# A change to a kernel

A Trainium2 kernel in raw Bass. Each change is traced through the code before it is run; then its result is given, and at the end why.

## The inputs

From the reference program:

~~~python
D_MODEL = 1024
BATCH = 1
SEQ = 256
DEPTH = 2
CHUNK = 64
D_MIX = D_MODEL
D_LRU = D_MIX // 2
LRU_BLOCKS = 8
LRU_BLOCK = D_LRU // LRU_BLOCKS
CONV_WIDTH = 4
LRU_C = 8.0
D_ATTN = D_MIX - D_LRU
HEAD_DIM = 64
N_Q_HEADS = D_ATTN // HEAD_DIM
N_KV_HEADS = 2
Q_PER_KV = N_Q_HEADS // N_KV_HEADS
D_KV = N_KV_HEADS * HEAD_DIM
WINDOW = 128
WINDOW_CHUNKS = WINDOW // CHUNK
BAND = WINDOW_CHUNKS * CHUNK
ROT_DIM = HEAD_DIM // 4
ROPE_THETA = 500000.0
MASK_VALUE = -1e30
OFF_GATE = D_LRU
OFF_Q = 2 * D_LRU
OFF_K = OFF_Q + D_ATTN
OFF_V = OFF_K + D_KV
D_IN = OFF_V + D_KV
D_FF = 2816
N_EXPERTS = 8
TOP_K = 2
D_FF_EXPERT = 2816
MOE_BLOCK = 256
N_DENSE = (DEPTH + 1) // 2
N_MOE = DEPTH // 2
DEEPNORM_ALPHA = (2 * DEPTH) ** 0.25
DEEPNORM_BETA = (8 * DEPTH) ** -0.25
LN_EPS = 1e-5
kernel_name = 'hybrid_rglru_swa_moe_deepnorm'
F32 = jnp.float32
~~~

The reference program's inputs, by name, type and shape:

~~~text
x: float32 [1, 256, 1024]
ln1_g: float32 [2, 1024]
ln1_b: float32 [2, 1024]
w_in: float32 [2, 1024, 1792]
conv_w: float32 [2, 4, 512]
conv_b: float32 [2, 512]
lru_wa: float32 [2, 8, 64, 64]
lru_ba: float32 [2, 512]
lru_wx: float32 [2, 8, 64, 64]
lru_bx: float32 [2, 512]
lru_lambda: float32 [2, 512]
attn_sink: float32 [2, 8]
w_out: float32 [2, 1024, 1024]
ln2_g: float32 [2, 1024]
ln2_b: float32 [2, 1024]
ffn_w_gate: float32 [1, 1024, 2816]
ffn_w_up: float32 [1, 1024, 2816]
ffn_w_down: float32 [1, 2816, 1024]
router_w: float32 [1, 1024, 8]
router_b: float32 [1, 8]
exp_w_gate: float32 [1, 8, 1024, 2816]
exp_w_up: float32 [1, 8, 1024, 2816]
exp_w_down: float32 [1, 8, 2816, 1024]
~~~

## The kernel

This version passes the check below. Parts that the changes do not touch are left out, as marked.

~~~python
from contextlib import ExitStack
import numpy as np
import concourse.bass as bass
from concourse import mybir
F32 = mybir.dt.float32
F32R = mybir.dt.float32r
I32 = mybir.dt.int32
U32 = mybir.dt.uint32
ALU = mybir.AluOpType
ACT = mybir.ActivationFunctionType
AX = mybir.AxisListType.X
P = 128
T = 256
NT = T // P
D = 1024
KT = D // P
DEPTH = 2
DLRU = 512
CT = DLRU // P
TAPS = 4
HD = 64
NH = 8
NKV = 2
CH = 64
ROT = 16
F = 2816
FC = 256
NCH = F // FC
NE = 8
ALPHA = float((2 * DEPTH) ** 0.25)
EPS = 1e-5
BIG = 1.0e6
PW = 2048
RING = 11
SPLIT = 3
HW = PW // 2
MIXP = 11
FFP = 3 * NCH
STREAM = 2 * MIXP + FFP
NPIECE = STREAM + NE * FFP
FFORDER = [("A", 0), ("B", 0)]
# ... lines 42 to 44 left out
STEP = {kc: i for i, kc in enumerate(FFORDER)}
H_AT = {STEP[("B", c)] + 1: c for c in range(NCH)}
T_AFTER = {(STEP[("A", 1)] if c == 0 else STEP[("D", c - 1)]): c for c in range(NCH - 1)}
HT_AT = {i + 1: c for i, c in T_AFTER.items()}
T_MID = STEP[("D", NCH - 2)]
SCAT_AFTER = {3: 0, 9: 1}
ACC_AT = {4: (0, 0), 7: (0, 1), 10: (1, 0), 13: (1, 1)}
ST_AFTER = 10
ST_AT = 11
S_AT = 14
GATHER_AFTER = {17: 0, 20: 1}
XG_AT = FFP - 1
WARM = {"start": 8, "mixer": 2, "dense": 12, "last_mixer": 18, "rank": 10, "slots": 10}
POOL_PIECES = (MIXP + 1, MIXP + FFP + 1)
CHANW = TAPS * CT + 4 * CT
PARW = CHANW + 2 * NH
class Steps:
    def __init__(self, eng, sem):
        self.eng, self.sem, self.base, self.k = eng, sem, 0, 0
    def link(self, ins):
        self.mark(ins)
        self.settle()
    def mark(self, ins):
        self.k += 1
        ins.then_inc(self.sem, 1)
    def settle(self):
        self.eng.wait_ge(self.sem, self.base + self.k)
def build(nc, W, x_d, par_d, wbd_d, gb_d, cst_d, rt_d, out_d):
    with ExitStack() as ctx:
        def sb(name, shape, dt=F32):
            return ctx.enter_context(nc.sbuf_tensor(name, shape, dt))
        def sem(name):
            return ctx.enter_context(nc.semaphore(name))
        raw = sb("raw", [P, RING, PW])
# ... lines 79 to 81 left out
        ah = sb("ah", [P, KT * T], F32R)
        al = sb("al", [P, KT * T], F32R)
        hth = sb("hth", [P, NT, FC], F32R)
        htl = sb("htl", [P, NT, FC], F32R)
        ident = sb("ident", [P, P])
        par = sb("par", [P, DEPTH, PARW])
        cs = sb("cs", [P, NT, 2, ROT])
        nsp = sb("nsp", [P, 5, DEPTH, CT])
        sm = sb("sm", [P, 4, 16])
        bnst = sb("bnst", [P, NT, 2, 6])
        mv = sb("mv", [P, NT, 2])
        rstd = sb("rstd", [P, NT])
        njob_i = sb("njob_i", [P, 1], I32)
        junk = sb("junk", [P, 8])
        with nc.sbuf_tensor("scr", [P, 10384], F32) as scr:
            pass
        rtab = sb("rtab", [P, 3 * P + KT * NE + NE])
        msc = sb("msc", [P, 224])
        S = sb("S", [P, NT, P], F32R)
        ST = sb("ST", [P, NT, P], F32R)
# ... lines 102 to 105 left out
        acc = sb("acc", [P, NT, D])
        yl = sb("yl", [P, D], F32R)
        xTh = ah[:, :].rearrange("p (k t) -> p k t", k=KT)
        xTl = al[:, :].rearrange("p (k t) -> p k t", k=KT)
        xgh = ah[:, 0:KT * P].rearrange("p (k s) -> p k s", k=KT)
        xgl = al[:, 0:KT * P].rearrange("p (k s) -> p k s", k=KT)
        def region(first, n, pat=None, **kw):
            r = scr[:, first:first + n]
            return r.rearrange(pat, **kw) if pat else r
# ... lines 115 to 138 left out
        rw2 = hth[:, 0, 0:KT * 2 * NE].rearrange("p (k a e) -> p k a e", k=KT, a=2)
        def small(first, n, pat=None, **kw):
            r = msc[:, first:first + n]
            return r.rearrange(pat, **kw) if pat else r
        lgs = he
# ... lines 144 to 150 left out
        wt = small(120, 2 * 18, "p (t e) -> p t e", t=NT)
        ps_ = small(156, 2 * 18, "p (t e) -> p t e", t=NT)
        wc = small(192, 2)
        pc = small(194, 2)
        cm = small(196, 2)
        far = small(200, 16, "p (t e) -> p t e", t=NT)
        hbuf = ((hth[:, :, :], htl[:, :, :]),
                tuple(a[:, 0:NT * FC].rearrange("p (t n) -> p t n", t=NT) for a in (yh, yl)))
        y32 = raw[:, RING - 1, 0:D]
        gbx = x[:, :, :]
        bank = ctx.enter_context(nc.psum_tensor("bank", [P, 8, 512], F32))
        raw_in = [sem(f"raw_in{s}") for s in range(RING)]
        first_in = sem("first_in")
        hi_rdy = sem("hi_rdy")
        lo_rdy = sem("lo_rdy")
        pool_lo = sem("pool_lo")
        used = sem("piece_used")
# ... lines 168 to 172 left out
        gb_in = sem("gb_in")
        rt_in = sem("rt_in")
        warm_rdy = sem("warm_rdy")
        x_rdy = sem("x_rdy")
# ... lines 177 to 202 left out
        rw_l = sem("rw_l")
        yh_sb = sem("yh_sb")
        xn_h = sem("xn_h")
        xn_l = sem("xn_l")
        acc0_rdy = sem("acc0_rdy")
        p_rdy = sem("p_rdy")
        pt_ps = sem("pt_ps")
        pt_sb = sem("pt_sb")
        o_ps = sem("o_ps")
        var_rdy = sem("var_rdy")
        std_rdy = sem("std_rdy")
        gu0_ps = sem("gu0_ps")
        silu_rdy = sem("silu_rdy")
        h_rdy = sem("h_rdy")
        hT_ps = sem("hT_ps")
        hTh_rdy = sem("hTh_rdy")
        hTl_rdy = sem("hTl_rdy")
        lgT_ps = sem("lgT_ps")
        lgT_sb = sem("lgT_sb")
# ... lines 222 to 234 left out
        sc_ps = sem("sc_ps")
        acc_rdy = sem("acc_rdy")
        dve_step = sem("dve_step")
# ... lines 238 to 241 left out
        SB = (0, 1, 7, 6)
        LB = (7, 1, 0, 6)
        def xbank(t, g):
            return 6 * t + g
        @block.sync
        def _(sp):
            sp.dma_start(x[:, 0, :], x_d[0]).then_inc(x_in[0], 16)
            sp.dma_start(ident[:], cst_d[:, 0:P]).then_inc(ident_in, 16)
            sp.dma_start(raw[:, 0, 0:HW], W[0][:, 0:HW]).then_inc(first_in, 16)
            sp.dma_start(x[:, 1, :], x_d[1]).then_inc(x_in[1], 16)
            sp.dma_start(raw[:, 0, HW:PW], W[0][:, HW:PW]).then_inc(raw_in[0], 16)
            for s in range(1, RING):
                sp.dma_start(raw[:, s, :], W[s]).then_inc(raw_in[s], 16)
            rounds = NPIECE // RING
            with sp.Fori(1, rounds) as r:
                for s in range(RING):
                    sp.wait_ge(lo_rdy, r * (2 * RING) + 2 * (s + 1 - RING))
                    sp.dma_start(raw[:, s, :], W[bass.ds(r * RING + s, 1)].rearrange("a p n -> (a p) n")
                                 ).then_inc(raw_in[s], 16)
            sp.wait_ge(tab_rdy, 1)
            njob = sp.value_load(njob_i[0:1, 0:1], min_val=NE, max_val=2 * NE)
            with sp.If(njob > NE):
                with sp.Fori(rounds, njob * (FFP // RING) + STREAM // RING) as r:
                    for s in range(RING):
                        sp.wait_ge(lo_rdy, r * (2 * RING) + 2 * (s + 1 - RING))
                        sp.dma_start(raw[:, s, :],
                                     W[bass.ds(r * RING + (s - NE * FFP), 1)].rearrange("a p n -> (a p) n")
                                     ).then_inc(raw_in[s], 16)
            for s in range(2):
                sp.wait_ge(lo_rdy, njob * (2 * FFP) + 2 * (STREAM + s + 1 - RING))
                sp.dma_start(raw[:, s, :], W[STREAM + s]).then_inc(raw_in[s], 16)
            for t in range(NT):
                for n in range(2):
                    sp.wait_ge(x_rdy, 2 * ((2 * DEPTH - 1) * NT + t) + n + 1)
                    sp.dma_start(out_d[t][:, n * 512:(n + 1) * 512],
                                 acc[:, t, n * 512:(n + 1) * 512]).then_inc(out_done, 16)
            sp.wait_ge(out_done, 16 * 2 * NT)
        @block.gpsimd
        def _(pool):
            pool.dma_start(par[:], par_d).then_inc(par_in, 16)
            pool.dma_start(cs[:], cst_d[:, P:P + 64].rearrange("p (t a n) -> p t a n", t=NT, a=2)).then_inc(cs_in, 16)
            def low(p):
                for h in range(2):
                    pool.wait_ge(hi_rdy, 2 * p + h + 1)
                    nc.gpsimd.tensor_tensor(wlo[:, p % SPLIT, h * HW:(h + 1) * HW], raw[:, p % RING, h * HW:(h + 1) * HW],
                                            whi[:, p % SPLIT, h * HW:(h + 1) * HW].bitcast(F32),
                                            ALU.subtract).then_inc(pool_lo, 1)
            for l in range(DEPTH):
                if l:
                    pool.wait_ge(x_rdy, 4 * l * NT)
                pool.dma_start(scr[:, 0:1024], wbd_d[l]).then_inc(wbd_in, 16)
                if l == DEPTH - 1:
                    pool.wait_ge(ylru_rdy, 2 * DEPTH)
                    pool.dma_start(rtab[:], rt_d).then_inc(rt_in, 16)
                pool.wait_ge(pt_ps, 4 * (l + 1))
                pool.dma_start(gb.rearrange("p a n -> p (a n)"), gb_d[2 * l]).then_inc(gb_in, 16)
                if l == 0:
                    low(POOL_PIECES[0])
                pool.wait_ge(x_rdy, 2 * NT * (2 * l + 1))
                if l == 0:
                    pool.dma_start(gb.rearrange("p a n -> p (a n)"), gb_d[1]).then_inc(gb_in, 16)
                    low(POOL_PIECES[1])
                else:
                    pool.wait_ge(acc0_rdy, NT)
                    pool.dma_start(gbx.rearrange("p a n -> p (a n)"), gb_d[3]).then_inc(gb_in, 16)
        @block.tensor
        def _(pe):
            def piece(p, h=1):
                if p in POOL_PIECES:
                    pe.wait_ge(pool_lo, 2 * POOL_PIECES.index(p) + h + 1)
                else:
                    pe.wait_ge(lo_rdy, 2 * p + h + 1)
            def transpose_x(ph, t):
                for g in range(2):
                    if ph == 0:
                        pe.wait_ge(x_in[t], 16)
                        pe.wait_ge(ident_in, 16)
                    else:
                        pe.wait_ge(x_rdy, 2 * (NT * (ph - 1) + t) + g + 1)
                    for k in range(4):
                        last = nc.tensor.transpose(bank[:, xbank(t, g), k * P:(k + 1) * P],
                                                   x[:, t, (4 * g + k) * P:(4 * g + k + 1) * P], ident[:])
                    last.then_inc(xT_ps, 1)
            def keep_warm(n, b):
                for _ in range(n):
                    nc.tensor.matmul(bank[:, b, :], ah[:, 4 * T:4 * T + P], ah[:, 4 * T:4 * T + 512],
                                     start=True, stop=True)
            def split_ready(ph, t, g):
                pe.wait_ge(xTl_rdy, 4 * ph + 2 * t + g + 1)
            def three(out, sh, sl, mh, ml, first, last):
                nc.tensor.matmul(out, sh, mh, start=first, stop=False, skip_group_check=True)
                nc.tensor.matmul(out, sh, ml, start=False, stop=False, skip_group_check=True)
                return nc.tensor.matmul(out, sl, mh, start=False, stop=last, skip_group_check=True)
            def mixer(l):
                p0 = l * (MIXP + FFP)
                def wslot(p):
                    s = p % SPLIT
                    return (whi[:, s, :].rearrange("p (k n) -> p k n", k=KT),
                            wlo[:, s, :].rearrange("p (k n) -> p k n", k=KT))
                def channels(p, b):
                    piece(p)
                    wh, wl = wslot(p)
                    for c in range(2):
                        for k in range(KT):
                            last = three(bank[:, b, c * T:(c + 1) * T], wh[:, k, c * P:(c + 1) * P],
                                         wl[:, k, c * P:(c + 1) * P], xTh[:, k, :], xTl[:, k, :], k == 0, k == KT - 1)
                            if c and k % 4 == 3:
                                last.then_inc(used, 1)
                def rows(p, b, t, first=False):
                    wh, wl = wslot(p)
                    for k in range(KT):
                        if k % 4 == 0:
                            if first:
                                split_ready(2 * l, t, k // 4)
                            piece(p, k // 4)
                        last = three(bank[:, b, t * 256:(t + 1) * 256], xTh[:, k, t * P:(t + 1) * P],
                                     xTl[:, k, t * P:(t + 1) * P], wh[:, k, :], wl[:, k, :], k == 0, k == KT - 1)
                        if t == NT - 1 and k % 4 == 3:
                            last.then_inc(used, 1)
                def gates(cp):
                    pe.wait_ge(wbd_in, 16 * (l + 1))
                    pe.wait_ge(uc_rdy, CT * l + 2 * cp + 2)
                    for g in range(2):
                        b = cp if g == 0 else 7 - cp
                        for c in range(2):
                            last = nc.tensor.matmul(bank[:, b, c * T:(c + 1) * T], wbd[:, g, 2 * cp + c, :],
                                                    uc[:, 2 * cp + c, :], start=True, stop=True)
                        last.then_inc(gate_ps, 1)
# ... lines 370 to 383 left out
                def heads(j):
                    return lambda t, k: (xTh[:, 2 * j + k, t * P:(t + 1) * P], xTl[:, 2 * j + k, t * P:(t + 1) * P])
# ... lines 386 to 453 left out
            def down(p, act_t, first, last_piece, t):
                for k in range(2):
                    piece(p, k)
                    last = downmm(p % SPLIT, k, act_t(t, k), first and k == 0, last_piece and k == 1, t)
                    if t == NT - 1:
                        last.then_inc(used, 1)
                if last_piece and t == 0:
                    last.then_inc(y0_ps, 1)
# ... lines 462 to 475 left out
            def gate_up(slot, half, k, th, tl, t, b):
                wh = whi[:, slot, k * 512:(k + 1) * 512]
                wl = wlo[:, slot, k * 512:(k + 1) * 512]
                kk = 4 * half + k
                return three(bank[:, b, :], th[:, kk, t * P:(t + 1) * P], tl[:, kk, t * P:(t + 1) * P],
                             wh, wl, kk == 0, kk == KT - 1)
            def transpose_h(src, nt):
                for t in range(nt):
                    for k in range(2):
                        last = nc.tensor.transpose(bank[:, 6 + t, k * P:(k + 1) * P], src(t, k), ident[:])
                last.then_inc(hT_ps, 1)
            def dense():
                def gate_up_tile(i, half, t):
                    for k in range(4):
                        if k % 2 == 0:
                            piece(MIXP + i, k // 2)
                        last = gate_up((MIXP + i) % SPLIT, half, k, xTh, xTl, t, t)
                        if i == 1 and t == 0:
                            if k == 1:
                                transpose_x(1, 1)
                            if k == 3:
                                last.then_inc(gu0_ps, 1)
                        if t == NT - 1 and k % 2:
                            last.then_inc(used, 1)
                def turn_h(c):
                    pe.wait_ge(h_rdy, NT * (c + 1))
                    if c:
                        pe.wait_ge(hTl_rdy, c)
                    transpose_h(lambda t, k: hs[:, t, k * P:(k + 1) * P], NT)
                keep_warm(WARM["mixer"], 6)
                for t in range(NT):
                    if t == 0:
                        transpose_x(1, t)
                    for half in range(2):
                        split_ready(1, t, half)
                        gate_up_tile(half, half, t)
                for i, (kind, c) in enumerate(FFORDER):
                    if i < 2:
                        continue
                    for t in range(NT):
                        if kind == "D":
                            if t == 0:
                                pe.wait_ge(hTl_rdy, c + 1)
                            hh, hl = hbuf[c % 2]
                            down(MIXP + i, lambda t, k: (hh[:, t, k * P:(k + 1) * P], hl[:, t, k * P:(k + 1) * P]),
                                 c == 0, c == NCH - 1, t)
                        else:
                            if kind == "A":
                                pe.wait_ge(h_rdy, NT * (c - 1) + t + 1)
                            gate_up_tile(i, "AB".index(kind), t)
                        if i == T_MID and t == 0:
                            turn_h(NCH - 1)
                    if i in T_AFTER:
                        turn_h(T_AFTER[i])
            def gather(b):
                for k in range(4):
                    kk = 4 * b + k
                    for n, (t, a) in enumerate(((0, xnh), (0, xnl), (1, xnh), (1, xnl))):
                        last = nc.tensor.matmul(bank[:, 4 + b, k * P:(k + 1) * P], a[:, t, kk * P:(kk + 1) * P],
                                                S[:, t, :], start=(n == 0), stop=(n == 3))
                last.then_inc(xg_ps, 1)
            def scatter(t, n, b):
                nc.tensor.matmul(bank[:, b, :], ST[:, t, :], yh[:, n * 512:(n + 1) * 512], start=True, stop=False)
                nc.tensor.matmul(bank[:, b, :], ST[:, t, :], yl[:, n * 512:(n + 1) * 512], start=False,
                                 stop=True).then_inc(sc_ps, 1)
            def router():
                keep_warm(WARM["last_mixer"], 6)
                for t in range(NT):
                    transpose_x(3, t)
                    split_ready(3, t, 1)
                    if t == 0:
                        pe.wait_ge(rw_l, 1)
                    for k in range(KT):
                        nc.tensor.matmul(bank[0:2 * NE, 2, t * P:(t + 1) * P], rw2[:, k].rearrange("p a e -> p (a e)"),
                                         xTh[:, k, t * P:(t + 1) * P], start=k == 0, stop=False, skip_group_check=True)
                        last = nc.tensor.matmul(bank[0:NE, 2, t * P:(t + 1) * P], rw2[:, k, 0, :],
                                                xTl[:, k, t * P:(t + 1) * P], start=False, stop=k == KT - 1,
                                                skip_group_check=True)
                    last.then_inc(lgT_ps, 1)
                for t in range(NT):
                    pe.wait_ge(lgT_sb, t + 1)
                    nc.tensor.transpose(bank[:, 3, 3 * NE + 2 * t * NE:3 * NE + 2 * (t + 1) * NE],
                                        lgs[0:2 * NE, t * P:(t + 1) * P], ident[0:2 * NE, 0:2 * NE]).then_inc(lg_ps, 1)
                keep_warm(WARM["rank"], 4)
                pe.wait_ge(mk_rdy, 1)
                nc.tensor.matmul(bank[:, 3, 0:NE], tri, mk[:, 0, :], start=True, stop=True)
                nc.tensor.matmul(bank[:, 3, NE:2 * NE], ones, mk[:, 0, :], start=True, stop=False)
                nc.tensor.matmul(bank[:, 3, NE:2 * NE], tri, mk[:, 1, :], start=False, stop=True)
                nc.tensor.matmul(bank[:, 3, 2 * NE:3 * NE], ones, mk[:, 0, :], start=True, stop=False)
                nc.tensor.matmul(bank[:, 3, 2 * NE:3 * NE], ones, mk[:, 1, :], start=False,
                                 stop=True).then_inc(pos_ps, 1)
                keep_warm(WARM["slots"], 4)
            mixer(0)
# ... lines 569 to 579 left out
                def turn_h(c):
                    pe.wait_ge(h_rdy, j * NCH + (sb0 + c + 1))
                    pe.wait_ge(hTl_rdy, j * NCH + (hb + c))
                    transpose_h(lambda t, k: he[:, k * P:(k + 1) * P], 1)
# ... lines 584 to 629 left out
        def _(act):
            def hi_half(p, h):
                if p == 0 and h == 0:
                    act.wait_ge(first_in, 16)
                elif p == 0 or h == 0:
                    act.wait_ge(raw_in[p % RING], 16 * (p // RING + 1))
                if p >= SPLIT:
                    act.wait_ge(used, 2 * (p - SPLIT) + h + 1)
                nc.scalar.activation(whi[:, p % SPLIT, h * HW:(h + 1) * HW], raw[:, p % RING, h * HW:(h + 1) * HW],
                                     ACT.Copy).then_inc(hi_rdy, 1)
            def hi(p):
                for h in range(2):
                    hi_half(p, h)
            def split_x(ph, t):
                for g in range(2):
                    act.wait_ge(xT_ps, 4 * ph + 2 * t + g + 1)
                    nc.scalar.activation(xTh[:, 4 * g:4 * g + 4, t * P:(t + 1) * P],
                                         bank[:, xbank(t, g), :].rearrange("p (k t) -> p k t", k=4),
                                         ACT.Copy).then_inc(xTh_rdy, 1)
            def std(ph, split):
                if ph % 2:
                    nc.scalar.activation(junk[:, ph:ph + 1], ident[:, 0:1], ACT.Sqrt)
                for t in range(NT):
                    act.wait_ge(var_rdy, NT * ph + t + 1)
                    nc.scalar.activation(rstd[:, t:t + 1], mv[:, t, 1:2], ACT.Sqrt).then_inc(std_rdy, 1)
                    if split:
                        split_x(ph + 1, t)
                    if ph == 2:
                        act.wait_ge(x_rdy, 2 * (2 * NT + t + 1))
                        nc.scalar.activation(xnh[:, t, :], x[:, t, :], ACT.Copy).then_inc(xn_h, 1)
                        act.wait_ge(lgT_ps, t + 1)
                        nc.scalar.activation(lgs[0:2 * NE, t * P:(t + 1) * P], bank[0:2 * NE, 2, t * P:(t + 1) * P],
                                             ACT.Copy).then_inc(lgT_sb, 1)
            def mixer(l):
                p0 = l * (MIXP + FFP)
                if l == 0:
                    act.wait_ge(nsp_rdy, 1)
                    nc.scalar.activation(nsp[:, 2], nsp[:, 1], ACT.Exp, scale=-1.0).then_inc(nsp_e, 1)
                    split_x(0, 0)
                    hi_half(0, 0)
# ... lines 670 to 673 left out
                def rows_out(j, b, o):
                    act.wait_ge(used, 2 * (p0 + j + 1))
                    nc.scalar.activation(qkv[:, :, o * 256:(o + 1) * 256],
                                         bank[:, b, :].rearrange("p (t n) -> p t n", t=NT),
                                         ACT.Copy).then_inc(qkv_sb, 1)
                    hi(p0 + j + 3)
                def sigmoids(cp):
                    for g in range(2):
                        b = cp if g == 0 else 7 - cp
                        act.wait_ge(gate_ps, 4 * l + 2 * cp + g + 1)
                        for c in range(2):
                            o = TAPS * CT + (1 + g) * CT + 2 * cp + c
                            last = nc.scalar.activation(ri[:, g, 2 * cp + c, :], bank[:, b, c * T:(c + 1) * T],
                                                        ACT.Sigmoid, bias=par[:, l, o:o + 1])
                        last.then_inc(sig_rdy, 1)
                rows_out(0, 2, 0)
                for j in range(2):
                    act.wait_ge(used, 2 * (p0 + j + 2))
                    nc.scalar.activation(up[:, 2 * j:2 * j + 2, TAPS:TAPS + T],
                                         bank[:, j, :].rearrange("p (c t) -> p c t", c=2), ACT.Copy).then_inc(u_sb, 1)
                    hi(p0 + 4 + j)
                rows_out(3, 3, 1)
# ... lines 696 to 699 left out
                act.wait_ge(sig_rdy, 4 * (l + 1))
                for c in range(CT):
                    nc.scalar.activation(avec[:, c, :], ri[:, 0, c, :], ACT.Exp, scale=nsp[:, 0, l, c:c + 1])
                for c in range(CT):
                    last = nc.scalar.activation(tmp[:, c, :], ri[:, 0, c, :], ACT.Tanh, scale=nsp[:, 1, l, c:c + 1])
                last.then_inc(at_rdy, 1)
                nc.scalar.activation(junk[:, 6 + l:7 + l], ident[:, 0:1], ACT.Sqrt)
                def gelu(j):
                    act.wait_ge(used, 2 * (p0 + 6 + j))
                    nc.scalar.activation(gel[:, 2 * j:2 * j + 2, :],
                                         bank[:, 5 + j, :].rearrange("p (c t) -> p c t", c=2),
                                         ACT.Gelu_apprx_tanh).then_inc(gelu_rdy, 1)
                for b in range(2):
                    act.wait_ge(qT_ps, 3 * l + b + 1)
                    nc.scalar.activation(qT[:, 2 * b:2 * b + 2, :], bank[:, 3 + b, :].rearrange("p (r t) -> p r t", r=2),
                                         ACT.Copy).then_inc(qT_sb, 1)
                act.wait_ge(qT_ps, 3 * l + 3)
                nc.scalar.activation(kT[:, :, CH:CH + T], bank[:, 2, :].rearrange("p (g t) -> p g t", g=NKV),
                                     ACT.Copy).then_inc(qT_sb, 1)
                act.wait_ge(v_rdy, l + 1)
                nc.scalar.activation(ri[:, 0], tmp[:], ACT.Sqrt).then_inc(sq_rdy, 1)
                gelu(0)
                act.wait_ge(used, 2 * (p0 + 7))
                for g in range(2):
                    act.wait_ge(ylru_rdy, 2 * l + g + 1)
                    nc.scalar.activation(xTh[:, 2 * g:2 * g + 2, :], tmp[:, 2 * g:2 * g + 2, :],
                                         ACT.Copy).then_inc(yh_rdy, 1)
                    if g == 0:
                        gelu(1)
# ... lines 729 to 757 left out
            def dense():
                def high_h(c):
                    act.wait_ge(hT_ps, c + 1)
                    nc.scalar.activation(hbuf[c % 2][0], bank[:, 6:8, 0:FC], ACT.Copy).then_inc(hTh_rdy, 1)
                nc.scalar.activation(junk[:, 4:5], ident[:, 0:1], ACT.Silu)
                for i in range(FFP):
                    if i == 0:
                        act.wait_ge(gu0_ps, 1)
                        nc.scalar.activation(hs[:, 0, :], bank[:, 0, 0:FC], ACT.Silu).then_inc(silu_rdy, 1)
                    if i in H_AT:
                        c = H_AT[i]
                        act.wait_ge(used, 2 * (MIXP + STEP[("B", c)] + 1))
                        if c:
                            act.wait_ge(hT_ps, c)
                        for t in range(0 if c else 1, NT):
                            nc.scalar.activation(hs[:, t, :], bank[:, t, 0:FC], ACT.Silu).then_inc(silu_rdy, 1)
                    if i in HT_AT:
                        high_h(HT_AT[i])
                    hi_half(MIXP + i + 2, 0)
                    if i == T_MID:
                        high_h(NCH - 1)
                    hi_half(MIXP + i + 2, 1)
                std(1, True)
            mixer(0)
            dense()
            mixer(1)
            act.wait_ge(tw_in, 1)
            nc.scalar.activation(tw[:, 1, :], tw[:, 0, :], ACT.Exp).then_inc(tw_e, 1)
            for t in range(NT):
                nc.scalar.activation(acc[:, t, :], x[:, t, :], ACT.Copy, scale=ALPHA).then_inc(acc0_rdy, 1)
            def split_rows(j):
                for b in range(2):
                    act.wait_ge(xg_ps, 2 * j + (b + 1))
                    nc.scalar.activation(xgh[:, 4 * b:4 * b + 4], bank[:, 4 + b, :].rearrange("p (k s) -> p k s", k=4),
                                         ACT.Copy).then_inc(xgh_rdy, 1)
            split_rows(0)
            act.wait_ge(tab_rdy, 1)
            njob = act.value_load(njob_i[0:1, 0:1], min_val=NE, max_val=2 * NE)
            hb = NCH
            with act.Fori(0, njob) as j:
                def high_h(c):
                    act.wait_ge(hT_ps, j * NCH + (hb + c + 1))
                    nc.scalar.activation(hth[:, c % 2, :], bank[:, 6, 0:FC], ACT.Copy).then_inc(hTh_rdy, 1)
                def silu(c):
                    act.wait_ge(used, j * (2 * FFP) + 2 * (STREAM + STEP[("B", c)] + 1))
                    act.wait_ge(hT_ps, j * NCH + (hb + c))
                    nc.scalar.activation(he[:], bank[:, c % 2, 0:FC], ACT.Silu).then_inc(silu_rdy, 1)
                nc.scalar.activation(junk[:, 5:6], ident[:, 0:1], ACT.Silu)
                for i in range(FFP):
# ... lines 807 to 814 left out
                    if i == ST_AT:
                        act.wait_ge(st_ps, j + 1)
                        nc.scalar.activation(ST[:], bank[:, 7, 0:2 * P].rearrange("p (t n) -> p t n", t=NT),
                                             ACT.Copy).then_inc(st_sb, 1)
                    if i == XG_AT:
                        split_rows(j + 1)
                    q = STREAM + i + 2
                    act.wait_ge(raw_in[q % RING], j * (16 * FFP // RING) + 16 * (q // RING + 1))
                    for h in range(2):
                        act.wait_ge(used, j * (2 * FFP) + (2 * (q - SPLIT) + h + 1))
                        nc.scalar.activation(whi[:, q % SPLIT, h * HW:(h + 1) * HW],
                                             raw[:, q % RING, h * HW:(h + 1) * HW], ACT.Copy).then_inc(hi_rdy, 1)
                        if i == T_MID and h == 0:
                            high_h(NCH - 1)
                        if i == 1 and h == 0:
                            silu(0)
            act.wait_ge(used, njob * (2 * FFP) + 2 * STREAM)
            for n in range(2):
                nc.scalar.activation(y32[:, n * 512:(n + 1) * 512], bank[:, 2 + n, :], ACT.Copy).then_inc(yh_last, 1)
            std(3, False)
        @block.vector
        def _(dve):
            chain = Steps(dve, dve_step)
            link = chain.link
            V = nc.vector
            def lo_half(p, h):
                after_pool = h == 0 and p - 1 in POOL_PIECES
                if after_pool:
                    dve.wait_ge(pool_lo, 2 * POOL_PIECES.index(p - 1) + 2)
                dve.wait_ge(hi_rdy, 2 * p + h + 1)
                V.tensor_tensor(wlo[:, p % SPLIT, h * HW:(h + 1) * HW], raw[:, p % RING, h * HW:(h + 1) * HW],
                                whi[:, p % SPLIT, h * HW:(h + 1) * HW].bitcast(F32),
                                ALU.subtract).then_inc(lo_rdy, 3 if after_pool else 1)
            def lo(p):
                for h in range(2):
                    lo_half(p, h)
            def split_x(ph, t):
                for g in range(2):
                    dve.wait_ge(xTh_rdy, 4 * ph + 2 * t + g + 1)
                    V.tensor_tensor(xTl[:, 4 * g:4 * g + 4, t * P:(t + 1) * P],
                                    bank[:, xbank(t, g), :].rearrange("p (k t) -> p k t", k=4),
                                    xTh[:, 4 * g:4 * g + 4, t * P:(t + 1) * P].bitcast(F32),
                                    ALU.subtract).then_inc(xTl_rdy, 1)
            def low_x(t):
                dve.wait_ge(xn_h, t + 1)
                V.tensor_tensor(xnl[:, t, :], x[:, t, :], xnh[:, t, :].bitcast(F32), ALU.subtract).then_inc(xn_l, 1)
            def norm(ph, last_piece):
                src, g2 = (acc, gbx) if ph == 3 else (x, gb)
                def residual(t):
                    if t == 0:
                        dve.wait_ge(y0_ps, ph + 1)
                    else:
                        dve.wait_ge(used, 2 * last_piece)
                    marks = []
                    for n in range(2):
                        sl = x[:, t, n * 512:(n + 1) * 512]
                        V.scalar_tensor_tensor(sl, sl, ALPHA, bank[:, 2 + 2 * t + n, :], ALU.mult,
                                               ALU.add).then_inc(chain.sem, 1)
                        chain.k += 1
                        marks.append(chain.base + chain.k)
                    return marks
                def stats(t, marks):
                    for n in range(2):
                        if marks:
                            dve.wait_ge(chain.sem, marks[n])
                        V.bn_stats(bnst[:, t, n, :], src[:, t, n * 512:(n + 1) * 512]).then_inc(chain.sem, 1)
                        chain.k += 1
                    dve.wait_ge(chain.sem, chain.base + chain.k)
                    link(V.bn_aggr(mv[:, t, :], bnst[:, t].rearrange("p a b -> p (a b)")))
                    V.tensor_scalar_add(mv[:, t, 1:2], mv[:, t, 1:2], EPS).then_inc(var_rdy, 1)
                def scale(t):
                    dve.wait_ge(gb_in, 16 * (ph + 1))
                    marks = []
                    for n in range(2):
                        sl = src[:, t, n * 512:(n + 1) * 512]
                        V.scalar_tensor_tensor(sl, sl, mv[:, t, 0:1], g2[:, 0, n * 512:(n + 1) * 512],
                                               ALU.subtract, ALU.mult).then_inc(chain.sem, 1)
                        chain.k += 1
                        marks.append(chain.base + chain.k)
                    dve.wait_ge(std_rdy, NT * ph + t + 1)
                    link(V.reciprocal(rstd[:, t:t + 1], rstd[:, t:t + 1]))
                    for n in range(2):
                        sl = src[:, t, n * 512:(n + 1) * 512]
                        dve.wait_ge(chain.sem, marks[n])
                        V.scalar_tensor_tensor(sl, sl, rstd[:, t:t + 1], g2[:, 1, n * 512:(n + 1) * 512],
                                               ALU.mult, ALU.add).then_inc(x_rdy, 1)
                if ph == 3:
                    return stats, scale
                stats(0, residual(0))
                scale(0)
                marks = residual(1)
                split_x(ph + 1, 0)
                stats(1, marks)
                scale(1)
                if ph == 2:
                    low_x(0)
                split_x(ph + 1, 1)
                if ph == 2:
                    low_x(1)
            def softplus():
                dve.wait_ge(par_in, 16)
                lam = par[:, :, TAPS * CT + 3 * CT:TAPS * CT + 4 * CT]
                link(V.tensor_scalar(nsp[:, 0], lam, -1.0, None, ALU.mult))
                V.tensor_tensor(nsp[:, 1], nsp[:, 0], lam, ALU.max).then_inc(nsp_rdy, 1)
# ... lines 919 to 1000 left out
                def low_y(g):
                    dve.wait_ge(yh_rdy, 4 * l + g + 1)
                    V.tensor_tensor(xTl[:, 2 * g:2 * g + 2, :], tmp[:, 2 * g:2 * g + 2, :],
                                    xTh[:, 2 * g:2 * g + 2, :].bitcast(F32), ALU.subtract).then_inc(yl_rdy, 1)
# ... lines 1005 to 1055 left out
            def dense():
                def low_h(c):
                    dve.wait_ge(hTh_rdy, c + 1)
                    hh, hl = hbuf[c % 2]
                    V.tensor_tensor(hl, bank[:, 6:8, 0:FC], hh.bitcast(F32), ALU.subtract).then_inc(hTl_rdy, 1)
                for i in range(FFP):
                    tiles = [0] if i == 0 else [] if i not in H_AT else range(0 if H_AT[i] else 1, NT)
                    for t in tiles:
                        dve.wait_ge(silu_rdy, NT * H_AT.get(i, 0) + t + 1)
                        V.tensor_tensor(hs[:, t, :], hs[:, t, :], bank[:, t, FC:2 * FC], ALU.mult).then_inc(h_rdy, 1)
                    if i in HT_AT:
                        low_h(HT_AT[i])
                    if MIXP + i + 2 in POOL_PIECES:
                        continue
                    lo_half(MIXP + i + 2, 0)
                    if i == T_MID:
                        low_h(NCH - 1)
                    lo_half(MIXP + i + 2, 1)
                norm(1, MIXP + FFP)
# ... lines 1075 to 1114 left out
            def one_hot(j):
                link(V.tensor_copy(pc.unsqueeze(2), ps_[:, :, bass.ds(j, 1)]))
                for t in range(NT):
                    ins = V.tensor_scalar(S[:, t, :], iota, pc[:, t:t + 1], None, ALU.is_equal)
                ins.then_inc(S_rdy, 1)
            def split_rows(j):
                for b in range(2):
                    dve.wait_ge(xgh_rdy, 2 * j + (b + 1))
                    V.tensor_tensor(xgl[:, 4 * b:4 * b + 4], bank[:, 4 + b, :].rearrange("p (k s) -> p k s", k=4),
                                    xgh[:, 4 * b:4 * b + 4].bitcast(F32), ALU.subtract).then_inc(xgl_rdy, 1)
            def add_up(count, t, n, b):
                dve.wait_ge(sc_ps, count)
                sl = acc[:, t, n * 512:(n + 1) * 512]
                V.scalar_tensor_tensor(sl, bank[:, b, :], wc[:, t:t + 1], sl, ALU.mult, ALU.add).then_inc(acc_rdy, 1)
# ... lines 1129 to 1137 left out
            LINKS = 2
            with dve.Fori(0, njob) as j:
                chain.base, chain.k = j * LINKS + c0, 0
                def make_h(c):
                    dve.wait_ge(silu_rdy, j * NCH + (sb0 + c + 1))
                    V.tensor_tensor(he[:], he[:], bank[:, c % 2, FC:2 * FC], ALU.mult).then_inc(h_rdy, 1)
                def low_h(c):
                    dve.wait_ge(hTh_rdy, j * NCH + (hb + c + 1))
                    V.tensor_tensor(htl[:, c % 2, :], bank[:, 6, 0:FC], hth[:, c % 2, :].bitcast(F32),
                                    ALU.subtract).then_inc(hTl_rdy, 1)
                for i in range(FFP):
# ... lines 1149 to 1164 left out
                    for h in range(2):
                        dve.wait_ge(hi_rdy, j * (2 * FFP) + (2 * q + h + 1))
                        V.tensor_tensor(wlo[:, q % SPLIT, h * HW:(h + 1) * HW], raw[:, q % RING, h * HW:(h + 1) * HW],
                                        whi[:, q % SPLIT, h * HW:(h + 1) * HW].bitcast(F32),
                                        ALU.subtract).then_inc(lo_rdy, 1)
                        if i == T_MID and h == 0:
                            low_h(NCH - 1)
                        if i == 1 and h == 0:
                            make_h(0)
                    if i in ACC_AT:
                        t, n = ACC_AT[i]
                        add_up(j * 4 + (2 * t + n + 1), t, n, 4 + n)
                assert chain.k == LINKS
            chain.sem, chain.base, chain.k = dve_tail, 0, 0
            link(V.tensor_copy(wc.unsqueeze(2), wt[:, :, bass.ds(njob, 1)]))
            stats, scale = norm(3, None)
            for t in range(NT):
                for n in range(2):
                    add_up(njob * 4 + (2 * t + n + 1), t, n, LB[2 * t + n])
                dve.wait_ge(acc_rdy, njob * 4 + 2 * (t + 1))
                link(V.memset(rstd[:, t:t + 1], 0.0))
                stats(t, None)
                scale(t)
def pack_weights(v):
    W = np.empty((NPIECE, P, PW), np.float32)
    at = 0
    def ff(wg, wu, wd, at):
        g = wg.reshape(2, 4, P, NCH, FC)
        u = wu.reshape(2, 4, P, NCH, FC)
        d = wd.reshape(NCH, 2, P, D)
        for i, (kind, c) in enumerate(FFORDER):
            if kind == "D":
                W[at + i] = d[c].transpose(1, 0, 2).reshape(P, PW)
            else:
                h = "AB".index(kind)
                dst = W[at + i].reshape(P, 4, 2, FC)
                dst[:, :, 0] = g[h, :, :, c].transpose(1, 0, 2)
                dst[:, :, 1] = u[h, :, :, c].transpose(1, 0, 2)
    for l in range(DEPTH):
        wi = v["w_in"][l].reshape(KT, P, 7, 256)
        for j in (4, 0, 1, 5, 6, 2, 3):
            W[at] = wi[:, :, j].transpose(1, 0, 2).reshape(P, PW)
            at += 1
        wo = v["w_out"][l].reshape(4, 2, P, D)
        for j in range(4):
            W[at] = wo[j].transpose(1, 0, 2).reshape(P, PW)
            at += 1
        if l == 0:
            ff(v["ffn_w_gate"][0], v["ffn_w_up"][0], v["ffn_w_down"][0], at)
            at += FFP
        else:
            for e in range(NE):
                ff(v["exp_w_gate"][0, e], v["exp_w_up"][0, e], v["exp_w_down"][0, e], at)
                at += FFP
    return W
def kernel(**inputs):
# ... lines 1221 to 1223 left out
    W = pack_weights(v)
# ... lines 1225 to 1260 left out
    aps = [nc.dram_tensor(k, a.shape, F32, kind="ExternalInput").ap() for k, a in arrays.items()]
    out = nc.dram_tensor("out_d", (NT, P, D), F32, kind="ExternalOutput").ap()
# ... lines 1263 to 1266 left out
~~~

## The check

Each version is built for the chip and then run in the instruction-level simulator with its race detector on. The run must end, and the outputs must be finite and agree with the reference within bounds. A version can fail by a data race, a semaphore race, a deadlock, NaN or inf, wrong values, a read of memory that it has not written, or a refusal by the build. The simulator fills memory that was never written with NaN and refuses most reads of bytes that still belong to an earlier tile.

## Change 1, to the kernel above

~~~diff
--- before.py
+++ after.py
@@ -54,7 +54,7 @@
 S_AT = 14
 GATHER_AFTER = {17: 0, 20: 1}
 XG_AT = FFP - 1
-WARM = {"start": 8, "mixer": 2, "dense": 12, "last_mixer": 18, "rank": 10, "slots": 10}
+WARM = {"start": 8, "mixer": 2, "dense": 12, "last_mixer": 18, "tile": 14, "rank": 10, "slots": 10}
 POOL_PIECES = (MIXP + 1, MIXP + FFP + 1)
 CHANW = TAPS * CT + 4 * CT
 PARW = CHANW + 2 * NH
@@ -92,7 +92,7 @@
         mv = sb("mv", [P, NT, 2])
         rstd = sb("rstd", [P, NT])
         njob_i = sb("njob_i", [P, 1], I32)
-        junk = sb("junk", [P, 8])
+        junk = sb("junk", [P, 9])
         with nc.sbuf_tensor("scr", [P, 10384], F32) as scr:
             pass
         rtab = sb("rtab", [P, 3 * P + KT * NE + NE])
@@ -156,6 +156,7 @@
         far = small(200, 16, "p (t e) -> p t e", t=NT)
         hbuf = ((hth[:, :, :], htl[:, :, :]),
                 tuple(a[:, 0:NT * FC].rearrange("p (t n) -> p t n", t=NT) for a in (yh, yl)))
+        ysc = raw[:, RING - 1, D:2 * D]
         y32 = raw[:, RING - 1, 0:D]
         gbx = x[:, :, :]
         bank = ctx.enter_context(nc.psum_tensor("bank", [P, 8, 512], F32))
@@ -209,6 +210,14 @@
         pt_ps = sem("pt_ps")
         pt_sb = sem("pt_sb")
         o_ps = sem("o_ps")
+        acc_done = sem("acc_done")
+        wc_rdy = sem("wc_rdy")
+        ysc_rdy = sem("ysc_rdy")
+        acc1_rdy = sem("acc1_rdy")
+        rs_rdy = sem("rs_rdy")
+        xc_rdy = sem("xc_rdy")
+        xs_rdy = sem("xs_rdy")
+        xb_rdy = sem("xb_rdy")
         var_rdy = sem("var_rdy")
         std_rdy = sem("std_rdy")
         gu0_ps = sem("gu0_ps")
@@ -269,10 +278,13 @@
                                      ).then_inc(raw_in[s], 16)
             for s in range(2):
                 sp.wait_ge(lo_rdy, njob * (2 * FFP) + 2 * (STREAM + s + 1 - RING))
-                sp.dma_start(raw[:, s, :], W[STREAM + s]).then_inc(raw_in[s], 16)
+                sp.dma_start(raw[:, s, 0:16], W[STREAM + s][:, 0:16]).then_inc(raw_in[s], 16)
             for t in range(NT):
                 for n in range(2):
-                    sp.wait_ge(x_rdy, 2 * ((2 * DEPTH - 1) * NT + t) + n + 1)
+                    if t == 0:
+                        sp.wait_ge(xb_rdy, n + 1)
+                    else:
+                        sp.wait_ge(x_rdy, 2 * (2 * DEPTH - 1) * NT + n + 1)
                     sp.dma_start(out_d[t][:, n * 512:(n + 1) * 512],
                                  acc[:, t, n * 512:(n + 1) * 512]).then_inc(out_done, 16)
             sp.wait_ge(out_done, 16 * 2 * NT)
@@ -304,6 +316,16 @@
                 else:
                     pool.wait_ge(acc0_rdy, NT)
                     pool.dma_start(gbx.rearrange("p a n -> p (a n)"), gb_d[3]).then_inc(gb_in, 16)
+                    pool.wait_ge(gb_in, 16 * 4)
+                    for n in range(2):
+                        pool.wait_ge(acc_done, 1)
+                        pool.wait_ge(ysc_rdy, n + 1)
+                        sl = acc[:, 1, n * 512:(n + 1) * 512]
+                        nc.gpsimd.tensor_tensor(sl, sl, ysc[:, n * 512:(n + 1) * 512], ALU.add).then_inc(acc1_rdy, 1)
+                    for n in range(2):
+                        pool.wait_ge(xs_rdy, n + 1)
+                        sl = acc[:, 0, n * 512:(n + 1) * 512]
+                        nc.gpsimd.tensor_tensor(sl, sl, gbx[:, 1, n * 512:(n + 1) * 512], ALU.add).then_inc(xb_rdy, 1)
         @block.tensor
         def _(pe):
             def piece(p, h=1):
@@ -540,20 +562,19 @@
                                  stop=True).then_inc(sc_ps, 1)
             def router():
                 keep_warm(WARM["last_mixer"], 6)
+                transpose_x(3, 0)
+                keep_warm(WARM["tile"], 4)
+                transpose_x(3, 1)
+                split_ready(3, 1, 1)
+                pe.wait_ge(rw_l, 1)
+                for k in range(KT):
+                    nc.tensor.matmul(bank[0:2 * NE, 2, 0:T], rw2[:, k].rearrange("p a e -> p (a e)"), xTh[:, k, :],
+                                     start=k == 0, stop=False, skip_group_check=True)
+                    last = nc.tensor.matmul(bank[0:NE, 2, 0:T], rw2[:, k, 0, :], xTl[:, k, :], start=False,
+                                            stop=k == KT - 1, skip_group_check=True)
+                last.then_inc(lgT_ps, 1)
+                pe.wait_ge(lgT_sb, 1)
                 for t in range(NT):
-                    transpose_x(3, t)
-                    split_ready(3, t, 1)
-                    if t == 0:
-                        pe.wait_ge(rw_l, 1)
-                    for k in range(KT):
-                        nc.tensor.matmul(bank[0:2 * NE, 2, t * P:(t + 1) * P], rw2[:, k].rearrange("p a e -> p (a e)"),
-                                         xTh[:, k, t * P:(t + 1) * P], start=k == 0, stop=False, skip_group_check=True)
-                        last = nc.tensor.matmul(bank[0:NE, 2, t * P:(t + 1) * P], rw2[:, k, 0, :],
-                                                xTl[:, k, t * P:(t + 1) * P], start=False, stop=k == KT - 1,
-                                                skip_group_check=True)
-                    last.then_inc(lgT_ps, 1)
-                for t in range(NT):
-                    pe.wait_ge(lgT_sb, t + 1)
                     nc.tensor.transpose(bank[:, 3, 3 * NE + 2 * t * NE:3 * NE + 2 * (t + 1) * NE],
                                         lgs[0:2 * NE, t * P:(t + 1) * P], ident[0:2 * NE, 0:2 * NE]).then_inc(lg_ps, 1)
                 keep_warm(WARM["rank"], 4)
@@ -657,9 +678,6 @@
                     if ph == 2:
                         act.wait_ge(x_rdy, 2 * (2 * NT + t + 1))
                         nc.scalar.activation(xnh[:, t, :], x[:, t, :], ACT.Copy).then_inc(xn_h, 1)
-                        act.wait_ge(lgT_ps, t + 1)
-                        nc.scalar.activation(lgs[0:2 * NE, t * P:(t + 1) * P], bank[0:2 * NE, 2, t * P:(t + 1) * P],
-                                             ACT.Copy).then_inc(lgT_sb, 1)
             def mixer(l):
                 p0 = l * (MIXP + FFP)
                 if l == 0:
@@ -703,7 +721,7 @@
                 for c in range(CT):
                     last = nc.scalar.activation(tmp[:, c, :], ri[:, 0, c, :], ACT.Tanh, scale=nsp[:, 1, l, c:c + 1])
                 last.then_inc(at_rdy, 1)
-                nc.scalar.activation(junk[:, 6 + l:7 + l], ident[:, 0:1], ACT.Sqrt)
+                nc.scalar.activation(junk[:, 7 + l:8 + l], ident[:, 0:1], ACT.Sqrt)
                 def gelu(j):
                     act.wait_ge(used, 2 * (p0 + 6 + j))
                     nc.scalar.activation(gel[:, 2 * j:2 * j + 2, :],
@@ -781,6 +799,9 @@
             mixer(0)
             dense()
             mixer(1)
+            act.wait_ge(lgT_ps, 1)
+            nc.scalar.activation(lgs[0:2 * NE, :], bank[0:2 * NE, 2, 0:T], ACT.Copy).then_inc(lgT_sb, 1)
+            nc.scalar.activation(junk[:, 6:7], ident[:, 0:1], ACT.Exp)
             act.wait_ge(tw_in, 1)
             nc.scalar.activation(tw[:, 1, :], tw[:, 0, :], ACT.Exp).then_inc(tw_e, 1)
             for t in range(NT):
@@ -831,7 +852,21 @@
             act.wait_ge(used, njob * (2 * FFP) + 2 * STREAM)
             for n in range(2):
                 nc.scalar.activation(y32[:, n * 512:(n + 1) * 512], bank[:, 2 + n, :], ACT.Copy).then_inc(yh_last, 1)
-            std(3, False)
+            nc.scalar.activation(junk[:, 3:4], ident[:, 0:1], ACT.Sqrt)
+            for n in range(2):
+                act.wait_ge(sc_ps, njob * 4 + (2 + n + 1))
+                act.wait_ge(wc_rdy, 1)
+                nc.scalar.activation(ysc[:, n * 512:(n + 1) * 512], bank[:, LB[2 + n], :], ACT.Copy,
+                                     scale=wc[:, 1:2]).then_inc(ysc_rdy, 1)
+            act.wait_ge(var_rdy, 3 * NT + 1)
+            nc.scalar.activation(rstd[:, 0:1], mv[:, 0, 1:2], ACT.Sqrt).then_inc(std_rdy, 1)
+            act.wait_ge(rs_rdy, 1)
+            for n in range(2):
+                act.wait_ge(xc_rdy, n + 1)
+                sl = acc[:, 0, n * 512:(n + 1) * 512]
+                nc.scalar.activation(sl, sl, ACT.Copy, scale=rstd[:, 0:1]).then_inc(xs_rdy, 1)
+            act.wait_ge(var_rdy, 3 * NT + 2)
+            nc.scalar.activation(rstd[:, 1:2], mv[:, 1, 1:2], ACT.Sqrt).then_inc(std_rdy, 1)
         @block.vector
         def _(dve):
             chain = Steps(dve, dve_step)
@@ -903,10 +938,12 @@
                 stats(0, residual(0))
                 scale(0)
                 marks = residual(1)
-                split_x(ph + 1, 0)
+                if ph < 2:
+                    split_x(ph + 1, 0)
                 stats(1, marks)
                 scale(1)
                 if ph == 2:
+                    split_x(ph + 1, 0)
                     low_x(0)
                 split_x(ph + 1, 1)
                 if ph == 2:
@@ -1176,15 +1213,27 @@
                         add_up(j * 4 + (2 * t + n + 1), t, n, 4 + n)
                 assert chain.k == LINKS
             chain.sem, chain.base, chain.k = dve_tail, 0, 0
-            link(V.tensor_copy(wc.unsqueeze(2), wt[:, :, bass.ds(njob, 1)]))
+            V.tensor_copy(wc.unsqueeze(2), wt[:, :, bass.ds(njob, 1)]).then_inc(wc_rdy, 1)
+            dve.wait_ge(wc_rdy, 1)
+            dve.wait_ge(acc_rdy, njob * 4)
+            V.memset(rstd[:], 0.0).then_inc(acc_done, 1)
             stats, scale = norm(3, None)
-            for t in range(NT):
-                for n in range(2):
-                    add_up(njob * 4 + (2 * t + n + 1), t, n, LB[2 * t + n])
-                dve.wait_ge(acc_rdy, njob * 4 + 2 * (t + 1))
-                link(V.memset(rstd[:, t:t + 1], 0.0))
-                stats(t, None)
-                scale(t)
+            for n in range(2):
+                add_up(njob * 4 + (n + 1), 0, n, LB[n])
+            dve.wait_ge(acc_rdy, njob * 4 + 2)
+            link(V.memset(mv[:], 0.0))
+            stats(0, None)
+            dve.wait_ge(gb_in, 16 * 4)
+            for n in range(2):
+                sl = acc[:, 0, n * 512:(n + 1) * 512]
+                V.scalar_tensor_tensor(sl, sl, mv[:, 0, 0:1], gbx[:, 0, n * 512:(n + 1) * 512],
+                                       ALU.subtract, ALU.mult).then_inc(xc_rdy, 1)
+                if n == 0:
+                    dve.wait_ge(std_rdy, 3 * NT + 1)
+                    V.reciprocal(rstd[:, 0:1], rstd[:, 0:1]).then_inc(rs_rdy, 1)
+            dve.wait_ge(acc1_rdy, NT)
+            stats(1, None)
+            scale(1)
 def pack_weights(v):
     W = np.empty((NPIECE, P, PW), np.float32)
     at = 0
~~~

### Trace

1. The diff, hunk by hunk.
 - `WARM` gains `"tile": 14`, and `junk` grows from 8 to 9 columns.
 - `ysc` names `raw[:, 10, 1024:2048]`. Eight semaphores are added.
 - The sync tail loads 16 columns into slots 0 and 1, and tile 0's stores wait on `xb_rdy`.
 - Pool gains adds on `acc[:, 1]` and `acc[:, 0]`.
 - `router()` puts `keep_warm(WARM["tile"], 4)` between the two transposes and runs one T-wide logit pass in bank 2.
 - ACT copies `lgs` once after `mixer(1)`, adds a dummy Exp on `junk[:, 6:7]` and moves the mixer's Sqrt dummies to columns 7 and 8.
 - The ACT tail writes `ysc`, scales `acc[:, 0]` and takes both square roots.
 - `norm` with ph 2 delays `split_x(3, 0)` on DVE until after `scale(1)`.
 - The DVE tail is rewritten around `wc_rdy`, `acc_done`, `xc_rdy`, `rs_rdy` and `acc1_rdy`.

2. Small places. The mixer dummies use `7 + l`, so l = 0, 1 gives columns 7 and 8 of 9, in bounds. The Exp dummy uses column 6 and the tail Sqrt uses 3. The growth is 4 bytes per partition.

3. Logit counts. PE increments `lgT_ps` once, ACT waits for 1, ACT increments `lgT_sb` once and PE waits for 1. The ACT copy reads 256 fp32 columns of bank 2, half a bank. Both transposes read `lgs` after that single wait. `split_ready(3, 1, 1)` waits `xTl_rdy >= 12 + 2 + 1 + 1 = 16`, which now covers both tiles, since DVE issues the t = 0 splits before the t = 1 splits. `rw_l` is still waited for. Bank 2 was read by `residual(0)`, which precedes `scale(0)` and the x_rdy values that `transpose_x(3, 0)` awaits. This pass is ordered.

4. Could the delayed DVE split deadlock? PE's `transpose_x(3, 1)` needs `x_rdy` 11 and 12, posted by `scale(1)`. That needs `std_rdy`, which ACT posts after `var_rdy` 6. ACT reaches it after `split_x(3, 0)` and `xnh` for t = 0, needing only `xT_ps` 13, 14 and `x_rdy` 10. None of these needs DVE's delayed split. Banks 0 and 1 keep tile 0's transpose meanwhile, as `xbank(1, g)` is 6 and 7. No cycle.

5. The new warm-up, first operand. `keep_warm` reads `ah[:, 4 * T:4 * T + P]` and `ah[:, 4 * T:4 * T + 512]`, columns 1024 to 1535. With `xTh` viewed as k by 256, those are k = 4 and k = 5, every token. Who writes them nearby? ACT's `split_x(3, 0)` with g = 1 writes `xTh[:, 4:8, 0:128]`, which includes columns 1024 to 1151 and 1280 to 1407. Does anything order the two?
 - ACT waits `xT_ps >= 4*3 + 0 + 1 + 1 = 14`. The increment to 14 sits on the last transpose of `transpose_x(3, 0)`.
 - PE issues that transpose first and the 14 warm-up matmuls next. No later PE increment is awaited by ACT before its write.
 - PE has no wait between that transpose and the first warm-up matmul, nor inside the loop. It does not wait for `xTh_rdy` 14.
 So the ACT write and the warm-up reads of the same bytes are both released by the same transpose. The first matmul may read before the write while the fourteenth reads during or after it. Nothing orders the pair.

6. Is this different from the other warm-ups? `keep_warm(WARM["last_mixer"], 6)` is issued before `transpose_x(3, 0)`. The Trainium skill's TensorE page says matmuls start and complete in program order, so `xT_ps` 13 implies those reads are over before ACT writes. `keep_warm(WARM["rank"], 4)` follows `lgT_sb` and the full `split_ready`, so both tiles' `xTh` writes are finished. Only the new call sits inside the window.

7. The new warm-up, output bank. It writes `bank[:, 4, :]` with `start=True`. Who uses bank 4 in norm with ph 2? `residual(t)` reads `bank[:, 2 + 2 * t + n, :]`; for t = 1, n = 0 that is bank 4. DVE order is `scale(0)`, then `residual(1)`. PE enters the warm-up after `x_rdy >= 2 * (2*2 + 0) + 1 + 1 = 10`, which the second half of `scale(0)` posts. `residual(1)` comes later on DVE, and PE never waits for it here. The matmul can overwrite tile 1's `w_out` result before or while DVE reads it. The Trainium skill's PSUM page says TensorE writing and VectorE reading one bank and quadrant at once is a collision error. The eight transposes delay PE somewhat, but a delay is not an order. Two unordered pairs thus arise from one line.

8. The tail, briefly, for an earlier or surer fault. ACT writes `ysc` after `used >= njob*2*FFP + 2*STREAM`. All pieces are then consumed, and PE's waits on `lo_rdy` cover DVE's reads of slot 10. Bank reads are `LB[2]` = 0 and `LB[3]` = 6 for ACT against 7 and 1 for DVE, so they are disjoint. Pool reads only SBUF operands, legal for it.

9. Tail counts. `acc_done` follows `acc_rdy >= njob*4`, closing the loop's `acc[:, 1]` writes against Pool. `xc_rdy` posts 1 and 2; `rs_rdy` posts 1 after `std_rdy` 7; ACT then scales and posts `xs_rdy` 1 and 2; Pool posts `xb_rdy` 1 and 2 for the stores. DVE waits `acc1_rdy` 2, and `scale(1)` waits `std_rdy` 8, then posts `x_rdy` 13 and 14. Sync waits for exactly 13 and 14. The chain has no cycle: Pool serves tile 1's adds first, needing only `ysc_rdy`, and then `xs_rdy`.

10. Weighing. The tail holds by its counts. The line `keep_warm(WARM["tile"], 4)` reads `ah` columns that ACT's `split_x(3, 0)` writes with no semaphore between them, and writes bank 4 while `residual(1)` may still have to read it. Both are missing orders on every schedule. Wrong values from an overwritten bank 4 are only possible on some timings, so they rank lower. The forecast is a data race in the router section, before the expert loop.

Verdict before the run: it fails with a data race (chance of passing: 4 in 100).

### Result

The version failed with a data race.

~~~text
PsumBankConflict: PSUM bank conflict (core 0): PE WRITE(bank) and the earlier DVE READ(bank) both use PSUM bank 4, partitions 0-31, and nothing orders them: the earlier instruction is DVE instruction #389 and engine PE is only synchronized with DVE instructions through #388.
Prior Instruction I-5388 : DVE TensorScalarPtr wait:S[piece_used]>=110 out=[dt.float32@x_set+1024:[[2048, 128], [1, 512]]] in=[dt.float32@x_set+1024:[[2048, 128], [1, 512]], 1.4142135623730951, dt.float32@bank_set+2048:[[4096, 128], [1, 512]]] op0=AluOpType.mult reverse0=False op1=AluOpType.add reverse1=False apply_transpose=False is_tensor_scalar_addr=False is_scalar_tensor_tensor=True is_tensor_tensor_scan=False negate_second_output=False  update:S[dve_step]++1
Current Instruction I-2684 :  PE Matmult out=[dt.float32@bank_set+2048:[[4096, 128], [1, 512]]] in=[dt.float32r@ah_set+1024:[[2048, 128], [1, 512]], dt.float32r@ah_set+1024:[[2048, 128], [1, 128]]] start_tensor_calc=True stop_tensor_calc=True tile_size=(128, 128) tile_position=(0, 0) 
~~~

## Trying a fix

Step 7 found it: DVE #389 is `residual(1)` reading bank 4, while PE, synchronized through #388, writes it from `keep_warm(WARM["tile"], 4)`. Step 5's `ah` race sits beside it. Repair: bank 6, already PE's warm-up bank here, plus a wait for `xTh_rdy` 14; waiting for DVE would idle PE.

~~~diff
--- before.py
+++ after.py
@@ -564,5 +564,6 @@
                 keep_warm(WARM["last_mixer"], 6)
                 transpose_x(3, 0)
-                keep_warm(WARM["tile"], 4)
+                pe.wait_ge(xTh_rdy, 14)
+                keep_warm(WARM["tile"], 6)
                 transpose_x(3, 1)
                 split_ready(3, 1, 1)
~~~

`keep_warm(WARM["last_mixer"], 6)` already writes bank 6 just before, and only `transpose_x(3, 1)` overwrites it. Count 14 is 4*3 + 2, posted by ACT's second half of `split_x(3, 0)`; that needs only `xT_ps` 13 and 14, so no cycle. The next `ah` writes wait for `xT_ps` 15, behind the warm-up. The main risk is a fault hidden in the rewritten tail or in left-out lines, though steps 3, 4 and 9 hold. Chance of passing: 85 in 100.

The patched version passed the check.

The run confirms that the `xTh_rdy` wait and bank 6 together pass the check; neither line was tested alone, and the patched version was not run on a chip. The patch cures the fault. It gives up the warm-up's overlap with ACT's `split_x(3, 0)`. ACT's earlier wait for `var_rdy` 5 adds no cycle: `xT_ps` 13 needs `x_rdy` 9, which DVE posts only after `std_rdy` 5, and ACT posts that after passing the wait.

## Why change 1 failed

The deciding rule is in the Trainium skill's PSUM page: TensorE writing and VectorE reading one bank and quadrant together is a hardware error. Before the change, the two printed bank 4 warm-ups, `keep_warm(WARM["rank"], 4)` and `keep_warm(WARM["slots"], 4)`, came after `split_ready(3, t, 1)` for t = 1, whose DVE instruction follows `residual(1)`. A chip could be harmed: a collision, or, if the write lands first, the first 512 columns of tile 1's mixer output lost (not run).

The trace in hindsight. Step 7 decided it. Step 9 has one false phrase: "needing only `ysc_rdy`". Pool's tile 1 adds also wait for `gb_in` 64 and `acc_done` 1; DVE posts `acc_done` before its tail sums, so the finding of no cycle stands. The `ah` pair of step 5 follows from the printed waits but is not named by the message; apart from the bank 4 pair, its values reach only discarded warm-up output. The patched version has neither pair. It also carries the tail unchanged, which supports steps 8 and 9 in the simulator only, apart from that phrase. The calls of `router()` and of `norm` with ph 2 stand in left-out lines, but the bodies that step 7 reads are printed and the message agrees with them.

To carry over. When a dummy matmul is inserted between two phases, list who still reads its output bank and who writes its source columns, and check the order of each. A reader that still needs the bank's contents must be covered by a PE wait already passed, and not merely the instructions just before it. A writer of the source columns may instead come after the matmul, if it waits for an increment that sits on a PE matmul or transpose issued behind it, as with `keep_warm(WARM["last_mixer"], 6)`.
